# A change to a kernel

A Trainium2 kernel in raw Bass. Each change is traced through the code before it is run; then its result is given, and at the end why.

## The inputs

From the reference program:

~~~python
D_MODEL = 1024
BATCH = 1
SEQ = 256
DEPTH = 1
DEC_BATCH = 1
DEC_SEQ = 1024
PAST_LEN = 128
HEAD_DIM = 64
A_HEADS = 8
A_KV_HEADS = 2
A_GROUP = A_HEADS // A_KV_HEADS
B_HEADS = 8
B_KV_HEADS = 2
B_GROUP = B_HEADS // B_KV_HEADS
A_WIDTH = A_HEADS * HEAD_DIM
B_WIDTH = B_HEADS * HEAD_DIM
KV_A_WIDTH = A_KV_HEADS * HEAD_DIM
KV_B_WIDTH = B_KV_HEADS * HEAD_DIM
Q_BLOCK = 128
WINDOW = 128
GRID_W = 64
ROPE_THETA = 10000.0
AXIS_DIM = HEAD_DIM // 2
N_BUCKETS = 32
MAX_DISTANCE = 128
N_EXPERTS = 16
CAPACITY_FACTOR = 2
D_FF = 2048
N_MOD = 6
EPS = 1e-6
NEG_INF = -1e30
SPLIT_POINTS = (
    A_WIDTH,
    A_WIDTH + KV_A_WIDTH,
    A_WIDTH + 2 * KV_A_WIDTH,
    A_WIDTH + 2 * KV_A_WIDTH + B_WIDTH,
    A_WIDTH + 2 * KV_A_WIDTH + B_WIDTH + KV_B_WIDTH,
    A_WIDTH + 2 * KV_A_WIDTH + B_WIDTH + 2 * KV_B_WIDTH,
    A_WIDTH + 2 * KV_A_WIDTH + B_WIDTH + 2 * KV_B_WIDTH + D_MODEL,
)
IN_COLS = A_WIDTH + 2 * KV_A_WIDTH + B_WIDTH + 2 * KV_B_WIDTH + 2 * D_MODEL
def setup_inputs(seed: int = 0) -> dict:
    key = jax.random.key(seed)
    ks = jax.random.split(key, 24)
    def nrm(k, shape, scale):
        return jax.random.normal(k, shape, jnp.float32) * scale
    def gain(k, shape):
        return 1.0 + 0.02 * jax.random.normal(k, shape, jnp.float32)
    return {
        "x_prompt": nrm(ks[0], (BATCH, SEQ, D_MODEL), 1.0),
        "x_sample": nrm(ks[1], (DEC_BATCH, DEC_SEQ, D_MODEL), 1.0),
        "c_prompt": nrm(ks[2], (BATCH, D_MODEL), 1.0),
        "c_sample": nrm(ks[3], (DEC_BATCH, D_MODEL), 1.0),
        "w_ada": nrm(ks[4], (DEPTH, D_MODEL, N_MOD * D_MODEL), 0.5 * D_MODEL ** -0.5),
        "b_ada": nrm(ks[5], (DEPTH, N_MOD * D_MODEL), 0.01),
        "norm1_g": gain(ks[6], (DEPTH, D_MODEL)),
        "w_in": nrm(ks[7], (DEPTH, D_MODEL, IN_COLS), D_MODEL ** -0.5),
        "q_norm_g": gain(ks[8], (DEPTH, HEAD_DIM)),
        "k_norm_g": gain(ks[9], (DEPTH, HEAD_DIM)),
        "sink": nrm(ks[10], (DEPTH, B_HEADS), 0.5),
        "w_branch_a": nrm(ks[11], (DEPTH, A_WIDTH, D_MODEL), A_WIDTH ** -0.5),
        "w_branch_b": nrm(ks[12], (DEPTH, B_WIDTH, D_MODEL), B_WIDTH ** -0.5),
        "w_out": nrm(ks[13], (DEPTH, D_MODEL, D_MODEL), D_MODEL ** -0.5),
        "norm2_g": gain(ks[14], (DEPTH, D_MODEL)),
        "w_router": nrm(ks[15], (DEPTH, D_MODEL, N_EXPERTS), D_MODEL ** -0.5),
        "w_e_gate": nrm(ks[16], (DEPTH, N_EXPERTS, D_MODEL, D_FF), D_MODEL ** -0.5),
        "w_e_up": nrm(ks[17], (DEPTH, N_EXPERTS, D_MODEL, D_FF), D_MODEL ** -0.5),
        "w_e_down": nrm(ks[18], (DEPTH, N_EXPERTS, D_FF, D_MODEL), D_FF ** -0.5),
        "rel_bias": nrm(ks[19], (N_BUCKETS, B_HEADS), 0.5),
        "norm_f_g": gain(ks[20], (D_MODEL,)),
    }
def setup_inputs(seed=0):
    import zlib
    import numpy as np
    out = dict(_drawn_inputs(seed))
    spreads = {}
    factors = {'b_ada': 8.0,
     'norm1_g': 8.0,
     'q_norm_g': 8.0,
     'k_norm_g': 8.0,
     'sink': 8.0,
     'norm2_g': 8.0,
     'rel_bias': 5.213,
     'norm_f_g': 2.952}
    for name, (base, spread) in spreads.items():
        noise = np.random.default_rng([zlib.crc32(name.encode()), seed]).standard_normal(out[name].shape)
        drawn = base * np.exp(spread * noise) if base else spread * noise
        out[name] = jnp.asarray(drawn.astype(out[name].dtype))
    for name, factor in factors.items():
        out[name] = (out[name] * factor).astype(out[name].dtype)
    return out
~~~

## The kernel

This version passes the check below. Parts that the changes do not touch are left out, as marked.

~~~python
from contextlib import ExitStack
import numpy as np
import concourse.bass as bass
from concourse import mybir
F32 = mybir.dt.float32
BF16 = mybir.dt.bfloat16
U32 = mybir.dt.uint32
ALU = mybir.AluOpType
ACT = mybir.ActivationFunctionType
AX = mybir.AxisListType
P = 128
D = 1024
KD = D // P
SEQ, DEC = 256, 1024
TOK = SEQ + DEC
NT = TOK // P
PT_TILES = SEQ // P
HD = 64
NPAIR = 4
QKV = 1536
# ... lines 21 to 31 left out
CH = 4096
# ... lines 33 to 39 left out
    return tuple(np.ascontiguousarray(x.reshape(8, P, HD).transpose(1, 0, 2)) for x in (c, s))
# ... lines 41 to 55 left out
def attention_items():
    items = []
    for br in (0, 1):
        for lo, hi in ((0, PT_TILES), (PT_TILES, NT)):
            for qt in range(lo, hi):
                kts = list(range(lo, hi)) if br == 0 else list(range(max(lo, qt - 1), min(hi, qt + 2)))
# ... lines 62 to 65 left out
def plan_steps(items):
# ... lines 67 to 69 left out
    for t in range(NT):
        s.append(("G", t))
        if t + 2 < NT:
            s.append(("X", t + 2))
        if t >= 1:
            s.append(("Q", t - 1))
        s.append(("N", t))
# ... lines 77 to 137 stand in the diff
            s.append(("RT", t - 2))
        if 0 <= t - 3 < NT:
            s.append(("AT", t - 3))
        if t == 6:
            s.append(("K", 0))
        if t < NT:
# ... lines 144 to 158 left out
def encoder(nc, x_p, x_s, c_p, c_s, w_ada, b_ada, n1g, w_in, qg, kg, sink, w_ba, w_bb, w_out, n2g, w_router,
            w_gate, w_up, w_down, rel_bias, nfg, rope_c, rope_s, onehot, y_p, y_s):
    items = attention_items()
    NI = len(items)
    steps = plan_steps(items)
    jobs = [j for s in steps for j in t_jobs(s, items)]
    job_at = {j: n for n, j in enumerate(jobs)}
# ... lines 166 to 168 left out
    win_v = w_in[0].rearrange("(k p) n -> p k n", p=P)
    wout_v = w_out[0].rearrange("(k p) n -> p k n", p=P)
    wbr_v = [w[0].rearrange("(v j p) n -> v p j n", v=2, j=NPAIR) for w in (w_ba, w_bb)]
# ... lines 172 to 178 left out
    with ExitStack() as ctx:
        def sb(name, shape, dt=F32):
            return ctx.enter_context(nc.sbuf_tensor(name, shape, dt))
        def sem(name):
            return ctx.enter_context(nc.semaphore(name))
        arena = sb("arena", [P, 50816])
        def at(o, *dims):
            n = int(np.prod(dims))
            v = arena[:, o:o + n]
            if len(dims) == 2:
                v = v.rearrange("p (a b) -> p a b", a=dims[0])
            if len(dims) == 3:
                v = v.rearrange("p (a b c) -> p a b c", a=dims[0], b=dims[1])
            if len(dims) == 4:
                v = v.rearrange("p (a b c d) -> p a b c d", a=dims[0], b=dims[1], c=dims[2])
            return v
        def half_words(o, *dims):
            v = arena[:, o:o + int(np.prod(dims)) // 2].bitcast(BF16)
            if len(dims) == 2:
                return v.rearrange("p (a b) -> p a b", a=dims[0])
            return v.rearrange("p (a b c) -> p a b c", a=dims[0], b=dims[1])
# ... lines 200 to 209 stand in the diff
        oneh = at(24600, RELW)[0:33]
        xt = at(R4, 2, D)
        xn = at(R4 + 2048, 2, D)
        raw = at(R4 + 4096, QKV)
        rawB = raw[:, 768:1280].rearrange("p (j v d) -> p j v d", j=NPAIR, v=2)
        sq = at(R4 + 5632, 10, HD)
        t2 = at(R4 + 6272, 10, HD)
# ... lines 217 to 239 stand in the diff
        h2T = [at(18432, KD, P), at(46592, KD, P)]
        affS = at(47616, DEC)[0:NE]
        stage = [0, CH, 2 * CH]
        split = [(3 + n) * CH for n in range(6)]
        B = 9 * CH
        hidT = [half_words(B + 2560 * n, 2, KF, SLOTS) for n in range(2)]
# ... lines 246 to 256 left out
        ident = sb("ident", [P, P])
        ones = sb("ones", [P, P])
# ... lines 259 to 263 left out
        A2 = sb("A2", [P, KD, 2])
# ... lines 265 to 271 left out
        den = sb("den", [P, 3, 8])
        rinv = sb("rinv", [P, 2, 8])
# ... lines 274 to 290 left out
        ps = ctx.enter_context(nc.psum_tensor("ps", [P, 8, 512], F32))
# ... lines 292 to 299 left out
        t_done = sem("t_done")
# ... lines 301 to 305 left out
        ssq = sem("ssq")
        rms_in, rms_sqrt = sem("rms_in"), sem("rms_sqrt")
        xn_ready = sem("xn_ready")
        g_done, g_free = sem("g_done"), [sem(f"g_free{n}") for n in range(5)]
# ... lines 310 to 318 stand in the diff
        wos_hi, wos_ready = sem("wos_hi"), sem("wos_ready")
        out_done, out_free = sem("out_done"), sem("out_free")
        xo_in = [sem("xo_in0"), sem("xo_in1")]
# ... lines 322 to 345 left out
        def split_half(slot, a):
            parts = half_words(split[slot], 2, CH)
# ... lines 348 to 359 left out
        DOWN = (1, 0, 2, 3)
        xe_groups = [(0, 3), (3, 6), (6, 8)]
        n_exp = lambda i, hh: 2 * i + hh + 1
        first_b = next(i for i, x in enumerate(items) if x[0] == 1)
        def window(i):
            qt, kts = items[i][2:]
# ... lines 366 to 368 left out
        def probs(i, hh):
            if items[i][0] == 0:
                return Pb[:, i % 2, hh, 0:len(items[i][3]) * P]
            return PbB[:, i % 4, hh, slice(*window(i)[0])]
        def piece(i, n):
# ... lines 374 to 379 stand in the diff
        def _(sp):
            rows = [(0, 8, c_p[0].rearrange("(r p) -> r p", p=P)), (8, 8, c_s[0].rearrange("(r p) -> r p", p=P)),
                    (16, 48, b_ada[0].rearrange("(r p) -> r p", p=P)),
                    (64, 8, n1g[0].rearrange("(r p) -> r p", p=P)), (72, 8, n2g[0].rearrange("(r p) -> r p", p=P))]
            for r, n, src in rows:
                sp.dma_start(vec[r:r + n, :], src).then_inc(small_in, 16)
# ... lines 386 to 389 left out
            for c in range(4):
                sp.dma_start(at(ada_slot[c], KD, 512), ada_v[:, :, c * 512:(c + 1) * 512]).then_inc(ada_in[c], 16)
# ... lines 392 to 398 left out
            for k in range(3):
                a, b = [(0, 3), (3, 6), (6, 8)][k]
                sp.dma_start(wr[:, a:b, :], w_router[0].rearrange("(k p) e -> p k e", p=P)[:, a:b, :])\
# ... lines 402 to 407 stand in the diff
            for t in range(2, NT):
                sp.wait_ge(xn_ready, t - 1)
                sp.dma_start(xt[:, t % 2], token_rows(x_d, t)).then_inc(x_in[t % 2], 16)
            sp.wait_ge(g_done, 3 * NT)
            for c in range(4, 6):
                sp.dma_start(at(ada_slot[c], KD, 512), ada_v[:, :, c * 512:(c + 1) * 512]).then_inc(ada_in[4 + c % 2], 16)
            sp.wait_ge(bias_out, 16)
# ... lines 415 to 438 stand in the diff
                kind, q = c % 3, c // 3
                if kind < 2:
                    src = (w_gate, w_up)[kind][0, d + 1].rearrange("(k p) n -> p k n", p=P)[:, :, q * 512:(q + 1) * 512]
                    sp.dma_start(at(stage[kind], KD, 512), src).then_inc(w_ld[kind], 16)
                else:
                    load_down(d, q, 2)
            def load_down(e, q, kind):
                src = w_down[0, e].rearrange("(k p) n -> p k n", p=P)[:, 4 * DOWN[q]:4 * DOWN[q] + 4, :]
                sp.dma_start(at(stage[kind], 4, D), src).then_inc(w_ld[kind], 16)
# ... lines 448 to 487 left out
            sp.wait_ge(y_out, 16 * NT)
        @block.gpsimd
        def _(gp):
            gp.memset(ident[:], 0.0).then_inc(const, 1)
            gp.memset(sel[:], 0.0).then_inc(const, 1)
            gp.memset(ones[:], 1.0).then_inc(const, 1)
            gp.memset(cS[:], 0.0).then_inc(const, 1)
            gp.wait_ge(const, 4)
            gp.affine_select(out=ident[:], in_=ident[:], compare_op=ALU.not_equal, fill=1.0, base=0,
                             pattern=[[-1, P]], channel_multiplier=1).then_inc(const, 1)
            for q in range(4):
                gp.affine_select(out=sel[:], in_=sel[:], compare_op=ALU.not_equal, fill=1.0, base=-32 * q,
                                 pattern=[[-1, 2]], channel_multiplier=1).then_inc(const, 1)
# ... lines 501 to 506 stand in the diff
                    gp.wait_ge(mm_ready, n + 1)
                    tmp = sig[:, n % 2, 0, 0:w]
                    cols = slice(s[2] * 512, s[2] * 512 + w)
                    gp.tensor_tensor(tmp, tmp, sig[:, n % 2, 1, 0:w], ALU.add).then_inc(msum, 1)
                    gp.wait_ge(msum, n + 1)
                    gp.tensor_tensor(mergedS[:, s[1], cols], tmp, ones[:, 0:1].to_broadcast([P, w]), ALU.mult).then_inc(mhigh, 1)
                    gp.wait_ge(mhigh, n + 1)
                    gp.tensor_tensor(mergedS[:, KD + s[1], cols], tmp, mergedS[:, s[1], cols], ALU.subtract)\
                        .then_inc(merged_ready, 1)
# ... lines 516 to 527 left out
            def split_rows(mods, highs, n, par):
                d0, d1 = xe_groups[n]
                src = xe32[:, (3 * par + n) % 2, 0:d1 - d0]
# ... lines 531 to 536 left out
            def split_hidden(e, p, highs, par):
                f = 2 * p
                src = hid32[:, f % 4:f % 4 + 2]
# ... lines 540 to 597 left out
        def _(ac):
            def job(s, n=0):
                j = job_at[(s, n)]
                ac.wait_ge(t_done, j + 1)
                return ps[:, bank_of(j)], t_free[j % 3]
# ... lines 603 to 614 left out
            for s in steps:
                k = s[0]
                if k == "vec":
                    b, free = job(s)
# ... lines 619 to 622 left out
                if k == "br":
                    b, free = job(s)
                    ac.activation(brow[:, s[1], :], b[:, 0:RELW], ACT.Copy).then_inc(brow_ready, 1)
                if k == "AR":
                    c = s[1]
                    b, free = job(s)
# ... lines 629 to 667 left out
                if k == "Q":
                    t = s[1]
                    for br in range(2):
# ... lines 671 to 676 stand in the diff
                    w = len(kts) * P
                    for hh in range(2):
                        ac.wait_ge(nm_ready, 2 * i + hh + 1)
                        if br == 0:
                            p_ = probs(i, hh)
                            src = ps[:, 2 * hh:2 * hh + 2].rearrange("p a b -> p (a b)")[:, 0:w]
                        else:
                            p_ = src = PbB[:, i % 4, hh, slice(*window(i)[1])]
                        ac.activation(p_, src, ACT.Exp, bias=nm[:, i % 4, hh:hh + 1],
                                      accum_out=den[:, i // NPAIR % 3, 2 * j + hh:2 * j + hh + 1]).then_inc(e_done, 1)
                if k == "TE" and not piece_vec(*s[1:]):
                    i, n = s[1:]
                    hh, a = piece(i, n)
# ... lines 690 to 714 stand in the diff
                if k == "GT":
                    n = s[1]
                    b, free = job(s)
                    if n < 4:
                        ins = ac.activation(gt1b[:, n // 2, (n % 2) * 512:(n % 2) * 512 + 512], b, ACT.Copy)
                    elif n < 6:
# ... lines 721 to 725 left out
                    ins.then_inc(gt_ready, 1)
                if k == "K" and s[1] == 1:
                    for b in range(2):
                        ac.wait_ge(x1_out[b], 16 * (NT // 2))
# ... lines 730 to 794 left out
        def _(ve):
            count = [0]
            def link(ins):
                count[0] += 1
                ins.then_inc(chain, 1)
                ve.wait_ge(chain, count[0])
            def job(s, n=0):
                j = job_at[(s, n)]
                ve.wait_ge(t_done, j + 1)
                return ps[:, bank_of(j)], t_free[j % 3]
# ... lines 805 to 843 left out
            for s in steps:
# ... lines 845 to 913 left out
                if k == "Q":
# ... lines 915 to 917 left out
                    b, free = job(s, 2)
# ... lines 919 to 926 left out
                if k == "MX":
                    i = s[1]
                    br, j, qt, kts = items[i]
                    w = len(kts) * P
                    if br == 0:
                        for hh in range(2):
                            ve.wait_ge(s_done, 2 * i + hh + 1)
                            src = ps[:, 2 * hh:2 * hh + 2].rearrange("p a b -> p (a b)")[:, 0:w]
                            ve.tensor_reduce(nm[:, i % 4, hh:hh + 1], src, AX.X, ALU.max, negate=True).then_inc(nm_ready, 1)
                    else:
# ... lines 937 to 939 left out
                        ve.wait_ge(t_done, job_at[(("T", old, n_parts(items[old]) - 1), 0)] + 1)
                        ve.wait_ge(s_done, 2 * i + 2)
# ... lines 942 to 944 left out
                        ve.tensor_tensor(p_, ps[:, 2 * (i % 2):2 * (i % 2) + 2, cols], both, ALU.add).then_inc(b_done, 1)
                        ve.wait_ge(b_done, n_add(i))
                        ve.tensor_reduce(nm[:, i % 4], p_, AX.X, ALU.max, negate=True).then_inc(nm_ready, 2)
                if k == "TE" and piece_vec(*s[1:]):
                    i, n = s[1:]
                    hh, a = piece(i, n)
                    b, free = job(("T", i, n))
# ... lines 952 to 982 stand in the diff
                    w = half_words(mws[m % 2], 2, MW)
                    ve.tensor_tensor(w[:, 1], at(mw, MW), w[:, 0], ALU.subtract).then_inc(ws_done, 1)
                if k == "WO":
                    h = s[1]
                    for q in range(2):
                        a = slice(2048 * q, 2048 * q + 2048)
                        ve.wait_ge(wos_hi, 2 * h + q + 1)
                        ve.tensor_tensor(wos[h][:, 1, a], wo[h].rearrange("p k n -> p (k n)")[:, a], wos[h][:, 0, a],
                                         ALU.subtract).then_inc(wos_ready, 1)
                if k == "GT":
                    n = s[1]
                    if n % 4 >= 2:
                        ve.wait_ge(t_done, job_at[(("GT", n - 2), 0)] + 1)
# ... lines 996 to 1000 left out
                if k == "M":
                    n = s[1] * 3 + s[2]
                    w = 256 if s[2] == 2 else 512
                    for b in range(2):
                        ve.wait_ge(sig_ready, 2 * n + 2)
                        x = sig[:, n % 2, b, 0:w]
                        ins = ve.tensor_tensor(x, x, ps[:, 4 * (n % 2) + 2 + b, 0:w], ALU.mult)
                    ins.then_inc(mm_ready, 1)
                if k == "XO":
                    t = s[1]
                    g = group_of(t)
                    ve.wait_ge(out_done, t + 1)
                    ve.wait_ge(xo_in[t % 2], 16 * (t // 2 + 1))
                    if t >= 2:
                        ve.wait_ge(x1_out[t % 2], 16 * (t // 2))
                    o = ps[:, 2 * (t % 2):2 * (t % 2) + 2].rearrange("p a b -> p (a b)")
                    ve.tensor_tensor(x1[:, t % 2], o, gt1b[:, g], ALU.mult).then_inc(out_free, 1)
                    ve.wait_ge(out_free, t + 1)
                    ve.tensor_tensor(x1[:, t % 2], x1[:, t % 2], xo[:, t % 2], ALU.add).then_inc(x1_ready, 1)
                    norm_in(NT + t)
                    ve.tensor_scalar(xn2[:, t % 2], x1[:, t % 2], rs[:, t % 2, 3:4], None, ALU.mult).then_inc(xn2_ready, 1)
# ... lines 1022 to 1024 left out
                if k == "RT":
                    t = s[1]
                    ve.wait_ge(r_done, t + 1)
                    ve.tensor_reduce(rst[:, t % 2, 0:1], ps[:, 4, 0:NE], AX.X, ALU.max, negate=True).then_inc(rmax, 1)
# ... lines 1029 to 1031 left out
                if k == "AT":
                    t = s[1]
                    b, free = job(s)
# ... lines 1035 to 1042 left out
                if k == "I":
                    for n, (dst, c) in enumerate(((idx[0], CAP_P), (idx4, P), (gv[0], P), (idx[1], CAP_S), (gv[1], CAP_S))):
                        b, free = job(s, n)
# ... lines 1046 to 1108 left out
            for t in range(NT):
                ve.wait_ge(f_ss, t + 1)
                ve.tensor_scalar(rs[:, t % 2, 5:6], rs[:, t % 2, 4:5], 1.0 / D, EPS, ALU.mult, ALU.add).then_inc(f_v, 1)
                ve.wait_ge(f_sq, t + 1)
                link(ve.reciprocal(rs[:, t % 2, 7:8], rs[:, t % 2, 6:7]))
                ve.scalar_tensor_tensor(out=finy[:, t], in0=fin[:, t], scalar=rs[:, t % 2, 7:8], in1=nfb,
                                        op0=ALU.mult, op1=ALU.mult).then_inc(y_ready, 1)
        @block.tensor
        def _(pe):
            freed = {}
            uses = [0, 0, 0]
            for n, (s, _) in enumerate(jobs):
                if s[0] == "br":
                    freed[n] = (brow_ready, s[1] + 1)
                elif s[0] == "AR":
                    freed[n] = (modrow_ready, s[1] + 1)
                elif s[0] == "AC":
# ... lines 1126 to 1131 stand in the diff
                    uses[n % 3] += 1
                    freed[n] = (t_free[n % 3], uses[n % 3])
            def bank(s, n=0):
                j = job_at[(s, n)]
                if j >= 3:
                    pe.wait_ge(*freed[j - 3])
                return ps[:, bank_of(j)]
            def split_product(out, w, x, start, stop):
                w_hi, w_lo = w
                x_hi, x_lo = x
                pe.matmul(out, w_hi, x_hi, start=start, stop=False)
                pe.matmul(out, w_hi, x_lo, start=False, stop=False)
                return pe.matmul(out, w_lo, x_hi, start=False, stop=stop)
# ... lines 1145 to 1148 left out
            for s in steps:
# ... lines 1150 to 1163 left out
                if k == "AR":
# ... lines 1165 to 1170 left out
                    for kk in range(KD):
                        q = kk % 4
                        ins = pe.matmul(b[32 * q:32 * q + 32, :], cS[:, kk, :], wv[:, kk, :], start=(kk < 4), stop=(kk >= 4),
                                        tile_position=(0, 32 * q))
                    ins.then_inc(t_done, 1)
                if k == "AC":
# ... lines 1177 to 1181 left out
                    for q in range(4):
                        ins = pe.matmul(b[:, 2 * q:2 * q + 2], mr[:, q * P:(q + 1) * P], sel[:], start=(q == 0), stop=True,
                                        skip_group_check=True)
                    ins.then_inc(t_done, 1)
                if k in ("X", "X2"):
                    t = s[1]
                    pe.wait_ge(xn_ready if k == "X" else xn2_ready, t + 1)
                    src = (xn if k == "X" else xn2)[:, t % 2]
                    for half in range(2):
                        b = bank(s, half)
                        for q in range(4):
                            kk = half * 4 + q
# ... lines 1194 to 1225 left out
                if k == "S":
                    i = s[1]
                    br, j, qt, kts = items[i]
# ... lines 1229 to 1244 left out
                    else:
# ... lines 1246 to 1248 left out
                        for hh in range(2):
                            r = slice(64 * hh, 64 * hh + 64)
                            pe.matmul(ps[:, 2 * (i % 2) + hh, slice(*window(i)[0])], qT[r, br, j, qt * P:(qt + 1) * P],
                                      kT[r, br, k0:k0 + w], start=True, stop=True, tile_position=(64 * hh, 0))\
                                .then_inc(s_done, 1)
                if k == "T":
                    i, n = s[1:]
                    hh, a = piece(i, n)
                    pe.wait_ge(e_done, 2 * i + hh + 1)
# ... lines 1258 to 1260 left out
                    ins.then_inc(t_done, 1)
                if k == "PV":
                    i = s[1]
                    br, j, qt, kts = items[i]
                    for n in range(n_parts(items[i])):
# ... lines 1266 to 1285 stand in the diff
                        ins = pe.matmul(b[:, q * P:(q + 1) * P], ones[:], dg[:, s[1] % 2, q, :], start=(q == 0), stop=True,
                                        skip_group_check=True)
                    ins.then_inc(t_done, 1)
                if k == "M":
                    m, c = s[1], s[2]
# ... lines 1291 to 1303 stand in the diff
                    for b in range(2):
                        wg = [half_words(o + KD * P // 2 * b, KD, P) for o in part]
                        for kk in range(KD):
# ... lines 1307 to 1312 stand in the diff
                        for kk in range(NPAIR):
                            ins = split_product(out, [x[:, kk, :] for x in wb],
                                                [oT[:, NPAIR * b + kk, 4 * c:4 * c + w // P, q * P:(q + 1) * P]
                                                 for q in range(2)], kk == 0, kk == NPAIR - 1)
                    ins.then_inc(m_done, 1)
# ... lines 1318 to 1332 stand in the diff
                if k == "RT":
                    t = s[1]
                    jx = job_at[(("X2", t), 1)]
                    pe.wait_ge(*freed[jx])
                    pe.wait_ge(*freed[jx - 1])
# ... lines 1338 to 1385 left out
            def down(q, slot, par):
# ... lines 1387 to 1393 left out
                for kf in range(4):
                    x_hi, x_lo = [hidT[par][:, n, 4 * DOWN[q] + kf, CAP_S:SLOTS] for n in range(2)]
                    for n, x in ((0, x_hi), (0, x_lo), (1, x_hi)):
                        for g in range(4):
                            ins = pe.matmul(ps[32 * g:32 * g + 32, 5, 0:256], x, wv[n][:, kf, 256 * g:256 * g + 256],
                                            start=q + kf == 0 and x is x_hi and n == 0, stop=q == 3 and kf == 3 and n == 1,
                                            tile_position=(0, 32 * g))
# ... lines 1401 to 1432 left out
            expert_tensor(NE - 1, 1, "last")
# ... lines 1434 to 1441 left out
def kernel(**inputs):
# ... lines 1443 to 1447 left out
    for name, a in [(n, inputs[n]) for n in _INS] + [("rope_c", cos), ("rope_s", sin), ("onehot", bucket_onehot())]:
        a = np.ascontiguousarray(a)
        arrays[name] = a
        args.append(nc.dram_tensor(name, a.shape, mybir.dt.from_np(a.dtype), kind="ExternalInput").ap())
    for name, shape in (("y_prompt", (1, SEQ, D)), ("y_sample", (1, DEC, D))):
        args.append(nc.dram_tensor(name, shape, F32, kind="ExternalOutput").ap())
# ... lines 1454 to 1456 left out
~~~

## The check

Each version is built for the chip and then run in the instruction-level simulator with its race detector on. The run must end, and the outputs must be finite and agree with the reference within bounds. A version can fail by a data race, a semaphore race, a deadlock, NaN or inf, wrong values, a read of memory that it has not written, or a refusal by the build. The simulator fills memory that was never written with NaN and refuses most reads of bytes that still belong to an earlier tile.

## Change 1, to the kernel above

~~~diff
--- before.py
+++ after.py
@@ -77,61 +77,64 @@
         if t + 3 < NT:
             s.append(("XP", t + 3))
     s.append(("Q", NT - 1))
-    c, s_ac, t, pv = 4, 4, 0, 0
+    c, s_ac, t, pv, normed = 4, 4, 0, 0, set()
     first_b = next(i for i, x in enumerate(items) if x[0] == 1)
-    normed = []
-    for i in range(len(items) + 5):
+    hs = 0
+    for i in range(len(items) + 4):
         if i == first_b:
             s.append(("Z",))
         parts = []
         if t < len(items) and t <= i - (1 if i <= first_b else 2):
             parts = [("T", t, n) for n in range(n_parts(items[t]))]
             t += 1
+        copies = [("TE",) + x[1:] for x in parts]
+        done = i - (4 if i <= first_b + 4 else 5)
+        if done >= 0 and done % NPAIR == 0 and done < len(items) and (done < first_b) == (i <= first_b + 4):
+            s.append(("RB", done // NPAIR))
         early = 2 if len(parts) == 4 else 0
-        s += parts[:early] + [("TE",) + x[1:] for x in parts[:early]]
+        s += parts[:early] + copies[:early]
         if i < len(items):
             s += [("S", i), ("MX", i)]
+        if s_ac < c:
+            s.append(("AC", s_ac))
+            s_ac += 1
         s += parts[early:3]
         if early:
-            s.append(("TE",) + parts[2][1:])
+            s += copies[early:3]
         if i < len(items):
             s.append(("EX", i))
-        last = parts[3:]
-        ready = pv < len(items) and pv <= (t - 2 if parts else t - 1)
-        if ready:
+        if pv < len(items) and pv <= (t - 2 if parts else t - 1):
+            if pv % NPAIR == NPAIR - 1:
+                s.append(("OT", pv // NPAIR))
             s.append(("PV", pv))
             pv += 1
-        s += last
-        s += [("TE",) + x[1:] for x in (last or parts)]
-        if normed:
-            s += [("OT", normed[0]), ("OL", normed[0])]
-            normed = []
-        if ready and pv % NPAIR == 0:
+        s += parts[3:] + copies[3 if early else 0:]
+        if pv and pv % NPAIR == 0 and (pv // NPAIR - 1,) not in normed:
             s.append(("NM", pv // NPAIR - 1))
-            normed = [pv // NPAIR - 1]
-        if c > 4 and s_ac < c:
-            s.append(("AC", s_ac))
-            s_ac += 1
-        if i >= first_b + 2 and i % 4 == 2 and c < 12:
+            normed.add((pv // NPAIR - 1,))
+        if i >= first_b - 6 and i % 2 == 0 and c < 12:
             s.append(("AR", c))
             c += 1
-    s.append(("A2",))
-    assert t == len(items) and pv == len(items) and not normed and s_ac == 12
-    s.append(("HS", 0))
-    s += [("GT", n) for n in range(4)]
-    s += [("WS", 0), ("HS", 1), ("HS", 2)]
+        if i >= first_b + 11 and i % 2 and hs < NT:
+            s.append(("HS", hs))
+            hs += 1
+        if i == len(items):
+            s += [("A2",), ("WS", 0)]
+    assert hs == NT
+    assert t == len(items) and pv == len(items) and len(normed) == len(items) // NPAIR and s_ac == 12
     for m in range(KD):
         s.append(("M", m, 0))
         if m + 1 < KD:
             s.append(("WS", m + 1))
         s.append(("M", m, 1))
         if m == KD - 1:
-            s.append(("WO", 0))
+            s += [("WO", 0), ("WO", 1)]
         s.append(("M", m, 2))
-    s.append(("WO", 1))
     for t in range(NT + 3):
         if t < NT:
             s.append(("O", t))
+        if t == 0:
+            s += [("GT", n) for n in range(4)]
         if 0 <= t - 1 < NT:
             s.append(("X2", t - 1))
         if 0 <= t - 2 < NT:
@@ -200,10 +203,11 @@
         hT = at(0, KD, TOK)
         qT = at(10240, 2, NPAIR, TOK)
         kT = at(20480, 2, TOK)
-        V = at(25600, 2, NT, P)
+        V = at(23552, 2, NT, P)
         R3, R4 = 28160, 40448
+        RH = 29184
         ada_slot = {c: o for c, o in enumerate([0, 4096, 10240, 14336])}
-        ada_slot.update({c: R3 + CH * (c % 2) for c in range(4, 12)})
+        ada_slot.update({c: RH + CH * (c % 2) for c in range(4, 12)})
         wqkv = [at(R3 + CH * c, KD, 512) for c in range(3)]
         brow = at(20480, 8, RELW)
         relb = at(26700, 8, P)[0:33]
@@ -217,23 +221,24 @@
         qf = at(R4 + 6912, 2, 10, HD)
         tabs = at(R4 + 8192, 4, 8, HD)
         modrow0 = at(R4 + 6912, 2, 512)
-        Pb = at(R4, 2, 2, 1024)
-        PbB = at(R4, 8, 386).rearrange("p (i h) w -> p i h w", h=2)
-        oh = at(R4 + 4096, 2, 512)
-        PT = at(R3 + 2 * CH, 2, 2, 8, P)
-        biasm = at(R4 + 6128, 8, 386)
-        modrow1 = at(R4 + 9216, 2, 512)
-        dg = at(R4, 2, 4, P)
+        Pb = at(41472, 2, 2, 1024)
+        PbB = at(41472, 8, 386).rearrange("p (i h) w -> p i h w", h=2)
+        PTs = [at(37376, 2, 2, 8, P), at(44560, 2, 2, 3, P)]
+        on = [at(45568, 2, 512), at(39424, 2, 512)]
+        rb = [at(23040, 512), at(40448, 512)]
+        biasm = at(46592, 8, 386)
+        modrow1 = at(49728, 2, 512)
+        dg = at(46592, 2, 4, P)
         oT = half_words(10240, 2 * NPAIR, NT, 2 * P)
-        hTs = half_words(R3, 2 * KD, TOK)
+        hTs = half_words(RH, 2 * KD, TOK)
         mergedS = half_words(0, 2 * KD, TOK)
         MW = 3 * KD * P
-        mw = 20480
-        mws = [mw + MW, 42496]
-        wo = [at(38400, KD, 512), at(38400 + CH, KD, 512)]
-        sig = at(46592, 2, 2, 512)
-        gt1b = at(48640, 2, D)
-        wos = [half_words(23552, 2, CH), half_words(28160, 2, CH)]
+        mw = 26112
+        mws = [20480, 43520]
+        wo = [at(39424, KD, 512), at(24576, KD, 512)]
+        sig = at(47616, 2, 2, 512)
+        gt1b = at(33280, 2, D)
+        wos = [half_words(20480, 2, CH), half_words(39424, 2, CH)]
         xo = at(12288, 2, D)
         x1 = at(14336, 2, D)
         xn2 = at(16384, 2, D)
@@ -310,9 +315,10 @@
         q_in, q_sqrt, qf_ready = sem("q_in"), sem("q_sqrt"), sem("qf_ready")
         s_done, nm_ready, e_done = sem("s_done"), sem("nm_ready"), sem("e_done")
         b_done = sem("b_done")
-        pv_done, o_norm = sem("pv_done"), sem("o_norm")
+        pv_done, o_norm, o_split = sem("pv_done"), sem("o_norm"), sem("o_split")
+        rinv_ready, rb_ready, rb_copied = sem("rinv_ready"), sem("rb_ready"), sem("rb_copied")
         dg_ready, gt_ready = sem("dg_ready"), sem("gt_ready")
-        o_hi, hs_hi, hs_done, ws_hi, ws_done = sem("o_hi"), sem("hs_hi"), sem("hs_done"), sem("ws_hi"), sem("ws_done")
+        o_high, hs_hi, hs_done, ws_hi, ws_done = sem("o_hi"), sem("hs_hi"), sem("hs_done"), sem("ws_hi"), sem("ws_done")
         mw_in, wo_in = [sem("mw_in0"), sem("mw_in1")], [sem("wo_in0"), sem("wo_in1")]
         m_done, sig_ready, mm_ready, merged_ready = sem("m_done"), sem("sig_ready"), sem("mm_ready"), sem("merged_ready")
         msum, mhigh = sem("msum"), sem("mhigh")
@@ -374,6 +380,10 @@
             return (n // 2, 4 * (n % 2)) if n_parts(items[i]) == 4 else (n, 0)
         def piece_vec(i, n):
             return items[i][0] == 0 and piece(i, n)[0] == 0
+        def on_of(g):
+            return on[NPAIR * g >= first_b][:, g % 2]
+        def rb_of(g):
+            return rb[NPAIR * g >= first_b]
         n_add = lambda i: i - first_b + 1
         block = ctx.enter_context(nc.Block())
         @block.sync
@@ -402,6 +412,13 @@
                     .then_inc(table_in, 16)
             for c in range(3):
                 sp.dma_start(wqkv[c], win_v[:, :, c * 512:(c + 1) * 512]).then_inc(win_in, 16)
+            def mw_load(m):
+                for b in range(2):
+                    c0 = QKV + b * D + m * P
+                    sp.dma_start(at(mw + 1024 * b, KD, P), win_v[:, :, c0:c0 + P]).then_inc(mw_in[m % 2], 16)
+                    for v in range(2):
+                        sp.dma_start(at(mw + 2048 + 512 * b, NPAIR, P)[v * 64:v * 64 + 64],
+                                     wbr_v[b][v][:, :, m * P:(m + 1) * P]).then_inc(mw_in[m % 2], 16)
             sp.wait_ge(brow_ready, 8)
             sp.dma_start(brow_d.ap()[0:P * 8 * RELW].rearrange("(p n) -> p n", p=P),
                          brow.rearrange("p h r -> p (h r)")).then_inc(bias_out, 16)
@@ -415,24 +432,17 @@
             sp.wait_ge(t_done, job_at[(("Q", NT - 1), 2)] + 1)
             skew = bass.AP(tensor=brow_d, offset=127, ap=[[8 * RELW - 1, P], [RELW, 8], [1, 384]])
             sp.dma_start(biasm[:, :, 1:385], skew).then_inc(bias_in, 16)
+            mw_load(0)
             for c in range(6, 12):
                 sp.wait_ge(t_done, job_at[(("AR", c - 2), 0)] + 1)
                 sp.dma_start(at(ada_slot[c], KD, 512), ada_v[:, :, c * 512:(c + 1) * 512]).then_inc(ada_in[4 + c % 2], 16)
-            sp.wait_ge(pv_done, NI)
-            for m in range(KD):
-                if m >= 1:
-                    sp.wait_ge(ws_done, m)
-                w = mw
-                for b in range(2):
-                    c0 = QKV + b * D + m * P
-                    sp.dma_start(at(w + 1024 * b, KD, P), win_v[:, :, c0:c0 + P]).then_inc(mw_in[m % 2], 16)
-                    for v in range(2):
-                        sp.dma_start(at(w + 2048 + 512 * b, NPAIR, P)[v * 64:v * 64 + 64],
-                                     wbr_v[b][v][:, :, m * P:(m + 1) * P]).then_inc(mw_in[m % 2], 16)
+            for m in range(1, KD):
+                sp.wait_ge(ws_done, m)
+                mw_load(m)
                 if m == 1:
-                    sp.wait_ge(gt_ready, 4)
+                    sp.wait_ge(o_split, NI // NPAIR)
                     sp.dma_start(wo[0], wout_v[:, :, 0:512]).then_inc(wo_in[0], 16)
-            sp.wait_ge(m_done, 3 * KD)
+            sp.wait_ge(ws_done, KD)
             sp.dma_start(wo[1], wout_v[:, :, 512:1024]).then_inc(wo_in[1], 16)
             sp.wait_ge(mm_ready, 3 * KD)
             def load_chunk(d, c):
@@ -501,6 +511,36 @@
                 gp.wait_ge(const, 6 + q)
             for s in steps:
                 k = s[0]
+                if k == "RB":
+                    g = s[1]
+                    if g:
+                        gp.wait_ge(t_done, job_at[(("OT", g - 1), 0)] + 1)
+                    if NPAIR * g == first_b:
+                        gp.wait_ge(pv_done, first_b)
+                    gp.wait_ge(rinv_ready, g + 1)
+                    gp.tensor_tensor(rb_of(g).rearrange("p (h d) -> p h d", d=HD),
+                                     ones[:, 0:HD].unsqueeze(1).to_broadcast([P, 8, HD]),
+                                     rinv[:, g % 2].unsqueeze(2).to_broadcast([P, 8, HD]), ALU.mult).then_inc(rb_ready, 1)
+                if k == "NM":
+                    g = s[1]
+                    br, _, qt, _ = items[NPAIR * g]
+                    o = oT[:, NPAIR * br:NPAIR * br + NPAIR, qt]
+                    src = on_of(g).rearrange("p (j q) -> p j q", j=NPAIR)
+                    gp.wait_ge(o_norm, g + 1)
+                    gp.tensor_tensor(o[:, :, 0:P], src, ones[:, 0:NPAIR].unsqueeze(2).to_broadcast([P, NPAIR, P]), ALU.mult)\
+                        .then_inc(o_high, 1)
+                    gp.wait_ge(o_high, g + 1)
+                    gp.tensor_tensor(o[:, :, P:2 * P], src, o[:, :, 0:P], ALU.subtract).then_inc(o_split, 1)
+                if k == "HS":
+                    t = s[1]
+                    if t == 0:
+                        gp.wait_ge(t_done, job_at[(("AR", 11), 0)] + 1)
+                        gp.wait_ge(pv_done, first_b)
+                    a, z = t * P, t * P + P
+                    gp.tensor_tensor(hTs[:, 0:KD, a:z], hT[:, :, a:z], ones[:, 0:KD].unsqueeze(2).to_broadcast([P, KD, P]),
+                                     ALU.mult).then_inc(hs_hi, 1)
+                    gp.wait_ge(hs_hi, t + 1)
+                    gp.tensor_tensor(hTs[:, KD:2 * KD, a:z], hT[:, :, a:z], hTs[:, 0:KD, a:z], ALU.subtract).then_inc(hs_done, 1)
                 if k == "M":
                     n = (s[1] * 3 + s[2])
                     w = 256 if s[2] == 2 else 512
@@ -671,6 +711,12 @@
                         b, free = job(s, br)
                         ac.activation(qT[:, br, :, t * P:(t + 1) * P], b.rearrange("p (j q) -> p j q", j=NPAIR),
                                       ACT.Copy, scale=1.0 if br == 0 else HD ** -0.5).then_inc(free, 1)
+                if k == "OT":
+                    g = s[1]
+                    b, free = job(s)
+                    if g >= 2:
+                        ac.wait_ge(o_split, g - 1)
+                    ac.activation(on_of(g), b, ACT.Copy).then_inc(rb_copied, 1)
                 if k == "EX":
                     i = s[1]
                     br, j, qt, kts = items[i]
@@ -690,25 +736,25 @@
                     b, free = job(("T", i, n))
                     if i >= 2:
                         ac.wait_ge(pv_done, i - 1)
+                    if i == first_b:
+                        ac.wait_ge(o_split, first_b // NPAIR)
                     z = min(4, len(items[i][3]) - a)
-                    ac.activation(PT[:, i % 2, hh, a:a + z, :], b[:, 0:z * P].rearrange("p (n q) -> p n q", n=z),
+                    ac.activation(PTs[items[i][0]][:, i % 2, hh, a:a + z, :], b[:, 0:z * P].rearrange("p (n q) -> p n q", n=z),
                                   ACT.Copy).then_inc(free, 1)
-                if k == "OT":
-                    br, _, qt, _ = items[NPAIR * s[1]]
-                    b, _ = job(s)
-                    ac.activation(oT[:, NPAIR * br:NPAIR * br + NPAIR, qt, 0:P], b.rearrange("p (j q) -> p j q", j=NPAIR),
-                                  ACT.Copy).then_inc(o_hi, 1)
-                if k == "HS":
-                    a, z = 512 * s[1], min(512 * s[1] + 512, TOK)
-                    ac.activation(hTs[:, 0:KD, a:z], hT[:, :, a:z], ACT.Copy).then_inc(hs_hi, 1)
                 if k == "WS":
                     m = s[1]
+                    if m == 0:
+                        ac.wait_ge(s_done, 2 * NI)
+                        ac.wait_ge(t_done, job_at[(("OT", first_b // NPAIR - 1), 0)] + 1)
                     ac.wait_ge(mw_in[m % 2], 96 * (m // 2 + 1))
                     ac.activation(half_words(mws[m % 2], 2, MW)[:, 0], at(mw, MW), ACT.Copy).then_inc(ws_hi, 1)
                 if k == "WO":
                     h = s[1]
                     ac.wait_ge(wo_in[h], 16)
-                    ac.wait_ge(m_done, 3 * KD - 3 if h == 0 else 3 * KD)
+                    if h == 0:
+                        ac.wait_ge(m_done, 3 * KD - 3)
+                    else:
+                        ac.wait_ge(wos_ready, 2)
                     for q in range(2):
                         a = slice(2048 * q, 2048 * q + 2048)
                         ac.activation(wos[h][:, 0, a], wo[h].rearrange("p k n -> p (k n)")[:, a], ACT.Copy).then_inc(wos_hi, 1)
@@ -952,31 +998,19 @@
                     if i >= 2:
                         ve.wait_ge(pv_done, i - 1)
                     z = min(4, len(items[i][3]) - a)
-                    ve.tensor_copy(PT[:, i % 2, hh, a:a + z, :], b[:, 0:z * P].rearrange("p (n q) -> p n q", n=z))\
+                    ve.tensor_copy(PTs[0][:, i % 2, hh, a:a + z, :], b[:, 0:z * P].rearrange("p (n q) -> p n q", n=z))\
                         .then_inc(free, 1)
+                if k == "RB":
+                    g = s[1]
+                    ve.wait_ge(e_done, 2 * NPAIR * (g + 1))
+                    if g >= 2:
+                        ve.wait_ge(rb_ready, g - 1)
+                    ve.reciprocal(rinv[:, g % 2], den[:, g % 3]).then_inc(rinv_ready, 1)
                 if k == "NM":
                     g = s[1]
-                    ve.wait_ge(e_done, 2 * NPAIR * (g + 1))
-                    link(ve.reciprocal(rinv[:, g % 2], den[:, g % 3]))
+                    ve.wait_ge(rb_copied, g + 1)
                     ve.wait_ge(pv_done, NPAIR * (g + 1))
-                    if g >= 2:
-                        ve.wait_ge(t_done, job_at[(("OT", g - 2), 0)] + 1)
-                    ve.tensor_tensor(oh[:, g % 2].rearrange("p (h d) -> p h d", d=HD),
-                                     ps[:, 4].rearrange("p (h d) -> p h d", d=HD),
-                                     rinv[:, g % 2].unsqueeze(2).to_broadcast([P, 8, HD]), ALU.mult).then_inc(o_norm, 1)
-                if k == "OL":
-                    g = s[1]
-                    br, _, qt, _ = items[NPAIR * g]
-                    b, free = job(("OT", g))
-                    ve.wait_ge(o_hi, g + 1)
-                    o = oT[:, NPAIR * br:NPAIR * br + NPAIR, qt]
-                    ve.tensor_tensor(o[:, :, P:2 * P], b.rearrange("p (j q) -> p j q", j=NPAIR), o[:, :, 0:P],
-                                     ALU.subtract).then_inc(free, 1)
-                if k == "HS":
-                    a, z = 512 * s[1], min(512 * s[1] + 512, TOK)
-                    ve.wait_ge(hs_hi, s[1] + 1)
-                    ve.tensor_tensor(hTs[:, KD:2 * KD, a:z], hT[:, :, a:z], hTs[:, 0:KD, a:z], ALU.subtract)\
-                        .then_inc(hs_done, 1)
+                    ve.tensor_tensor(on_of(g), ps[:, 4], on_of(g), ALU.mult).then_inc(o_norm, 1)
                 if k == "WS":
                     m = s[1]
                     ve.wait_ge(ws_hi, m + 1)
@@ -1126,6 +1160,8 @@
                     freed[n] = (mod_ready, s[1] + 1)
                 elif s[0] == "GT":
                     freed[n] = (gt_ready, s[1] + 1)
+                elif s[0] == "OT":
+                    freed[n] = (rb_copied, s[1] + 1)
                 elif s[0] == "I":
                     freed[n] = (idx_ready, jobs[n][1] + 1)
                 else:
@@ -1266,20 +1302,23 @@
                         pe.wait_ge(*freed[job_at[(("T", i, n), 0)]])
                     if i % NPAIR == 0 and i:
                         pe.wait_ge(o_norm, i // NPAIR)
-                    for hh in range(2):
-                        o = j * P + hh * HD
-                        for n, kt in enumerate(kts):
-                            ins = pe.matmul(ps[:, 4, o:o + HD], PT[:, i % 2, hh, n, :], V[:, br, kt, hh * HD:hh * HD + HD],
-                                            start=(n == 0), stop=(n == len(kts) - 1))
+                    for n, kt in enumerate(kts):
+                        for hh in range(2):
+                            ins = pe.matmul(ps[hh * 64:hh * 64 + 64, 4, j * P:(j + 1) * P],
+                                            V[:, br, kt, hh * 64:hh * 64 + 64], PTs[br][:, i % 2, hh, n, :],
+                                            start=(n == 0), stop=(n == len(kts) - 1), tile_position=(0, 64 * hh))
                     ins.then_inc(pv_done, 1)
                 if k == "OT":
                     g = s[1]
-                    pe.wait_ge(o_norm, g + 1)
+                    pe.wait_ge(rb_ready, g + 1)
                     b = bank(s)
                     for j in range(NPAIR):
-                        ins = pe.transpose(b[:, j * P:(j + 1) * P], oh[:, g % 2, j * P:(j + 1) * P], ident[:])
+                        ins = pe.matmul(b[:, j * P:(j + 1) * P], rb_of(g)[:, j * P:(j + 1) * P], ident[:],
+                                        start=(j == 0), stop=True, skip_group_check=True)
                     ins.then_inc(t_done, 1)
                 if k == "GT":
+                    if s[1] == 0:
+                        pe.wait_ge(mm_ready, 3 * KD)
                     b = bank(s)
                     pe.wait_ge(dg_ready, s[1] + 1)
                     for q in range(4):
@@ -1291,13 +1330,14 @@
                     n = m * 3 + c
                     w = 256 if c == 2 else 512
                     if n == 0:
+                        pe.wait_ge(b_done, n_add(NI - 1))
+                    if n == 1:
                         drained()
-                        pe.wait_ge(*freed[job_at[(("OT", NI // NPAIR - 1), 0)]])
-                        pe.wait_ge(e_done, 2 * NI)
+                        pe.wait_ge(o_norm, NI // NPAIR)
                     if c == 0:
                         pe.wait_ge(ws_done, m + 1)
                     if m == 0:
-                        pe.wait_ge(hs_done, c + 1)
+                        pe.wait_ge(hs_done, min(4 * c + 4, NT))
                     if n >= 2:
                         pe.wait_ge(mm_ready, n - 1)
                     part = [mws[m % 2] + MW // 2 * q for q in range(2)]
@@ -1307,6 +1347,8 @@
                             split_product(ps[:, 4 * (n % 2) + b, 0:w], [x[:, kk, :] for x in wg],
                                           [hTs[:, q * KD + kk, c * 512:c * 512 + w] for q in range(2)],
                                           kk == 0, kk == KD - 1)
+                    if n == 0:
+                        pe.wait_ge(o_split, NI // NPAIR)
                     for b in range(2):
                         wb = [half_words(o + KD * P + NPAIR * P // 2 * b, NPAIR, P) for o in part]
                         out = ps[:, 4 * (n % 2) + 2 + b, 0:w].rearrange("p (t q) -> p t q", q=P)
@@ -1318,15 +1360,16 @@
                 if k == "O":
                     t = s[1]
                     if t == 0:
-                        pe.wait_ge(mm_ready, 3 * KD)
-                        pe.wait_ge(merged_ready, 3 * KD)
+                        pe.wait_ge(mm_ready, 3 * KD - 1)
+                    if t % 4 == 0:
+                        pe.wait_ge(merged_ready, 3 * (KD - 1) + t // 4 + 1)
                     if t >= 2:
                         pe.wait_ge(out_free, t - 1)
-                    for u, h in {0: ((0, 0), (1, 0), (0, 1)), 1: ((1, 1),)}.get(t, ((t, 0), (t, 1))):
+                    for h in range(2):
                         pe.wait_ge(wos_ready, 2 * h + 2)
                         for kk in range(KD):
-                            ins = split_product(ps[:, 2 * (u % 2) + h],
-                                                [mergedS[:, n * KD + kk, u * P:(u + 1) * P] for n in range(2)],
+                            ins = split_product(ps[:, 2 * (t % 2) + h],
+                                                [mergedS[:, n * KD + kk, t * P:(t + 1) * P] for n in range(2)],
                                                 [wos[h][:, n, kk * 512:(kk + 1) * 512] for n in range(2)],
                                                 kk == 0, kk == KD - 1)
                     ins.then_inc(out_done, 1)
~~~

### Trace

1. Hunks in order.
 - Plan: RB is added; OT, NM, HS, AC, AR, WS, WO and GT are reordered; OL goes; GT 0..3 now follow ("O", 0).
 - Layout: V, ada slots, Pb, PT, on, rb, biasm, modrow1, dg, hTs, mw, mws, wo, sig, gt1b and wos move in the arena.
 - Semaphores: o_split, rinv_ready, rb_ready and rb_copied are added.
 - sync: mw_load(0) comes early; wo[0] waits o_split instead of gt_ready; wo[1] waits ws_done.
 - gpsimd: takes RB, NM's split and HS.
 - scalar: OT copies to `on`; TE, WS and WO get new waits.
 - vector: reciprocal in RB, product in NM; OL and HS leave.
 - freed: OT uses rb_copied.
 - tensor: PV is transposed into bank 4, OT becomes a matmul with ident, and GT, M and O get new waits.

2. Plan counts. 10 tiles, 4 pairs and 2 branches give NI = 80 and first_b = 40. AR runs at i = 34, 36, ..., 48 (8 trips, c 4..11), each AC one i later. HS runs at i = 51, 53, ..., 69: ten, so `assert hs == NT` holds. In branch 0, T(i-1) and PV(i-2) run at i; RB(g) at i = 4g+4 and OT(g) at 4g+5. In branch 1, T(i-2) and PV(i-3) run at i; RB(g) at 4g+5 and OT(g) at 4g+6. At i = 44, done = 40 is skipped by `(done < first_b) == (i <= first_b + 4)`, and i = 45 takes it. PV(79) falls at i = 82, inside range(84). The plan closes.

3. Arena in words: kT 20480..23040, rb[0] ..23552, V ..26112, mw ..29184, hTs ..39424. Ada slots 29184..37376, PTs[0] 37376..41472, Pb 41472..45568, on[0] ..46592, biasm 46592..49680, modrow1 49728..50752, below 50816. PbB ends at 44560; PTs[1] is 44560..46096 and overlaps on[0]. on[1] 39424..40448 and rb[1] 40448..40960 lie in PTs[0].

4. Do these overlaps have waits? PTs[1] over on[0]: `ac.wait_ge(o_split, first_b // NPAIR)` at i = first_b. rb[1] over PTs[0]: `gp.wait_ge(pv_done, first_b)`. on[1] over PTs[0]: OT(10) follows rb_ready 11, which follows that same wait. hTs over ada slots and PTs[0]: HS 0 waits AR 11's t_done and pv_done 40. All close.

5. Does V now meet the early buffers? brow starts at 20480, 8*RELW words; the skew reaches column 127+383 = 510, so RELW is at least 511 and brow ends at 24568 or later. V's branch 0, tiles 0..7, lies at 23552..24576. brow is read by the DMA that raises bias_out; the old V at 25600 was clear of it. V's writer is left out, so whether it waits for bias_out stays open: a possible race.

6. PV. The output is [64, 128] at partitions 64*hh, columns j*128. The two hh groups interleave in one bank but in different quadrants; the Trainium skill's PSUM page says a start clears bits per bank and quadrant, so neither clears the other's open group. Pairs j follow one another. OT forms rb.T: partition hh*64+d of block j holds rinv of head 2j+hh, matching den's `2 * j + hh`. The product matches on layout. VectorE takes one PSUM input. GpSimd operands are all SBUF. Legal.

7. Rotation. rinv[g%2] waits rb_ready g-1; rb waits the OT g-1 transpose; on waits o_split g-1. OT's bank is freed by rb_copied and no t_free count is expected, since the new elif precedes the uses branch. These agree.

8. oT over qT: group (br, qt) writes words 10240 + 5120*br + 1280*j + 128*qt, exactly the qT tile that group alone reads. o_norm follows pv_done, so S is complete. Closed.

9. M. n = 0 uses banks 0..3, last read by the bias adds: `pe.wait_ge(b_done, n_add(NI - 1))`. That wait also covers sig over biasm. n = 1 uses banks 4..7 after drained() and o_norm 20. mws[0] over kT and rb[0] waits `s_done, 2 * NI` and OT 9. mws[1] over PbB and PTs[1]: WS(1) follows M(0,0) on scalar; scalar's M body is left out, but m = 1's load waits ws_done 1 and sig needs m_done. wo[0] waits o_split 20. wo[1] over mw waits ws_done 8. wos[1] over wo[0] waits wos_ready 2. wos[0] over mws[0] waits m_done 21, after m = 6. No cycle of waits appears.

10. O. O(0) uses banks 0 and 1, last used by n = 22; mm_ready 23 covers it. merged_ready 22 for t = 0, 23 for t = 4 and 24 for t = 8 match the three column chunks of m = 7. GT waits mm_ready 24 before banks 5..7. Closed.

11. gt1b. Who orders its write before its read? Scalar writes `gt1b[:, n // 2, ...]` in GT and raises gt_ready. Vector's XO reads it: `ve.tensor_tensor(x1[:, t % 2], o, gt1b[:, g], ALU.mult)`, behind `ve.wait_ge(out_done, t + 1)`, xo_in and, from t = 2, x1_out. None is gt_ready.
 Before the change one chain was: `sp.wait_ge(gt_ready, 4)` → wo[0] load → wo_in → WO → wos_ready → O(0) → out_done. The diff replaces that wait by `sp.wait_ge(o_split, NI // NPAIR)`.

12. Does another path replace it? In the tensor queue O(0) now precedes GT 0, so out_done = 1 can come before any GT matmul, let alone scalar's copy. Vector's own GT step makes dg and, for n = 2 and 3, waits t_done of GT 0 and 1: matmuls finished, not scalar's copies. The freed entry (gt_ready, 1) is a wait of tensor, at the job three later. X2(0) on tensor needs xn2_ready, which is after XO(0). So XO(0) reads gt1b[0], words 33280..34304, with no printed order against scalar's GT 0 and 1. Those words last held hTs. The bodies left out (vector's GT lines, the xo loads) could hold a wait, but nothing printed does, and XO's old lines show none was needed.
 From t = 3 on tensor's bank waits may order later reads through out_done, but XO(0) is not saved.

13. Remaining: gt1b also lies in split slot 5 (32768..36864), while ("K", 0) runs at t == 6; K's body is left out. Another possible overlap, undecided.

14. Ranking. The missing gt_ready order before XO(0) follows from printed lines on every schedule: a vector read of gt1b that nothing orders after scalar's write. V over brow, if unguarded, is met earlier but is the same kind of fault. No deadlock or build refusal was found. The forecast is a data race on SBUF.

Verdict before the run: it fails with a data race (chance of passing: 10 in 100).

### Result

The version failed with a data race.

~~~text
RaceCondition: Single-core race (core 0)
READ(arena) without proper synchronization with prior op WRITE(arena) which is Activation instruction #535, but this READ is only synchronized with Activation instructions through #534.
Prior Instruction I-3133 : ACT Activation wait:S[t_done]>=328 out=[dt.float32@arena_set+33280:[[50816, 128], [1, 512]]] in=[dt.float32@ps_set+2560:[[4096, 128], [1, 512]], 0, 1, 0] func=ActivationFunctionType.Copy  update:S[gt_ready]++1
Current Instruction I-6387 : DVE TensorTensor wait:S[xo_in0]>=16 out=[dt.float32@arena_set+14336:[[50816, 128], [1, 1024]]] in=[dt.float32@ps_set:[[4096, 128], [1, 1024]], dt.float32@arena_set+33280:[[50816, 128], [1, 1024]]] op=AluOpType.mult  update:S[out_free]++1
~~~

## Trying a fix

Steps 11 and 12 found this fault: I-3133 is scalar's copy of ("GT", 0) from bank 5 into arena word 33280, #535, and I-6387 is XO(0)'s product, ordered only through #534. One `gt_ready` wait of 4 before XO(0) also covers `gt1b[1]`, read from XO(2) on.

~~~diff
--- before.py
+++ after.py
@@ -1045,4 +1045,6 @@
                     g = group_of(t)
                     ve.wait_ge(out_done, t + 1)
+                    if t == 0:
+                        ve.wait_ge(gt_ready, 4)
                     ve.wait_ge(xo_in[t % 2], 16 * (t // 2 + 1))
                     if t >= 2:
~~~

Scalar raises `gt_ready` once per GT in queue order, so 4 covers both rows of `gt1b`. GT 0 to 3 precede XO(0) in the plan, and none of their printed waits needs XO, so no cycle appears. Any later increment comes after the counted ones on scalar. The main remaining risk is step 13: `gt1b` at 33280..35328 lies in split slot 5, and the left-out body of ("K", 0) may write there before XO(9). Chance of passing: 62 in 100.

The patched version passed the check.

The run confirms that the added wait orders the copy before XO(0); the patched version was not run on a chip. The patch cures the fault and keeps the new plan and layout. It orders slightly more than XO(0) needs: XO(0) also waits for GT 2 and 3, which fill `gt1b[1]`. That this row is first read at XO(2) is likely from `PT_TILES` of 2, since `group_of` is left out. The risk forecast in K's body did not show in the check.

## Why change 1 failed

The deciding rule comes from the code and the message: a semaphore chain must run to the reader from the completion increment of the write, or from an increment ordered after that write has completed. In the kernel before the change, GT 0..3 preceded M and WO in the plan, so that vector's waits on scalar's later increments there ordered XO(0) after the copies; `sp.wait_ge(gt_ready, 4)` before the wo[0] load gave XO(0) one more such chain. The Trainium skill's architecture page says that engines run in parallel and meet only through semaphores, so a chip could multiply by whatever the words held, likely old hTs data; not run on a chip.

The trace in hindsight. Steps 11 and 12 decided it and hold: they followed the lost gt_ready chain to XO(0) and noted that vector's t_done waits cover matmuls only.

Step 5's doubt, V over brow, rested on V's unprinted writer; the patched version keeps that layout and the race detector accepts it. Step 13's doubt, gt1b in split slot 5 (32768..36864), rested on K's left-out body; the patched version keeps that too. Both are settled for the simulator only. Step 9 on mws[1] leaned on scalar's left-out M body, and the passing run agrees with it. Step 12 leaned on vector's left-out GT lines; the message confirms that they held no sufficient wait.

To carry over. When a wait on one queue is replaced, or its producer is moved later in the plan, list every access that was ordered only through the chain of loads and semaphores behind that wait, and check that each still has a path from the completion of the access that it must follow, by that access's own increment or by one ordered after it.
